# A change to a kernel

A Trainium2 kernel in raw Bass. Each change is traced through the code before it is run; then its result is given, and at the end why.

## The inputs

From the reference program:

~~~python
D_MODEL = 1024
BATCH = 1
SEQ = 1024
DEPTH = 2
CHUNK = 64
N_A = DEPTH // 2
N_B = DEPTH - N_A
HEAD_DIM = 64
H_A = D_MODEL // HEAD_DIM
D_ATT = H_A * HEAD_DIM
Q_BLOCK = 128
H_B = D_MODEL // HEAD_DIM
KV_B = 4
GROUP_B = H_B // KV_B
WINDOW = 128
N_WIN_CHUNKS = WINDOW // CHUNK
D_FF = 2816
CONV_W = 3
EPS = 1e-6
NEG = -1e30
kernel_name = "yoco_fox_swa_sink_convffn_adaln"
_drawn_inputs = setup_inputs
def setup_inputs(seed: int = 0) -> dict:
    key = jax.random.key(seed)
    ks = jax.random.split(key, 24)
    D = D_MODEL
    nrm = jax.random.normal
    f32 = jnp.float32
    return {
        "x": nrm(ks[0], (BATCH, SEQ, D), f32),
        "c": nrm(ks[1], (BATCH, D), f32),
        "ada_w": nrm(ks[2], (DEPTH, D, 6 * D), f32) * (0.5 * D ** -0.5),
        "ada_b": nrm(ks[3], (DEPTH, 6 * D), f32) * 0.02,
        "norm1_g": 1.0 + 0.02 * nrm(ks[4], (DEPTH, D), f32),
        "norm2_g": 1.0 + 0.02 * nrm(ks[5], (DEPTH, D), f32),
        "a_w_in": nrm(ks[6], (N_A, D, 3 * D_ATT + H_A), f32) * D ** -0.5,
        "a_b_f": 2.0 + 0.5 * nrm(ks[7], (N_A, H_A), f32),
        "a_w_o": nrm(ks[8], (N_A, D_ATT, D), f32) * D_ATT ** -0.5,
        "kv_ada_w": nrm(ks[9], (D, 2 * D), f32) * (0.5 * D ** -0.5),
        "kv_ada_b": nrm(ks[10], (2 * D,), f32) * 0.02,
        "kv_norm_g": 1.0 + 0.02 * nrm(ks[11], (D,), f32),
        "kv_w": nrm(ks[12], (D, 2 * KV_B * HEAD_DIM), f32) * D ** -0.5,
        "b_w_q": nrm(ks[13], (N_B, D, H_B * HEAD_DIM), f32) * D ** -0.5,
        "b_sinks": nrm(ks[14], (N_B, H_B), f32),
        "b_w_o": nrm(ks[15], (N_B, H_B * HEAD_DIM, D), f32) * (H_B * HEAD_DIM) ** -0.5,
        "ffn_w_up": nrm(ks[16], (DEPTH, D, 2 * D_FF), f32) * D ** -0.5,
        "ffn_conv_w": nrm(ks[17], (DEPTH, CONV_W, 2 * D_FF), f32) * CONV_W ** -0.5,
        "ffn_conv_b": nrm(ks[18], (DEPTH, 2 * D_FF), f32) * 0.02,
        "ffn_w_down": nrm(ks[19], (DEPTH, D_FF, D), f32) * D_FF ** -0.5,
        "final_g": 1.0 + 0.02 * nrm(ks[20], (D,), f32),
    }
def setup_inputs(seed=0):
    import zlib
    import numpy as np
    out = dict(_drawn_inputs(seed))
    spreads = {}
    factors = {'norm1_g': 8.0,
     'norm2_g': 6.618,
     'kv_ada_b': 8.0,
     'kv_norm_g': 8.0,
     'b_sinks': 4.38,
     'ffn_conv_b': 7.198,
     'final_g': 2.937}
    for name, (base, spread) in spreads.items():
        noise = np.random.default_rng([zlib.crc32(name.encode()), seed]).standard_normal(out[name].shape)
        drawn = base * np.exp(spread * noise) if base else spread * noise
        out[name] = __import__('jax').numpy.asarray(drawn.astype(out[name].dtype))
    for name, factor in factors.items():
        out[name] = (out[name] * factor).astype(out[name].dtype)
    return out
~~~

## The kernel

This version passes the check below. Parts that the changes do not touch are left out, as marked.

~~~python
from contextlib import ExitStack
import numpy as np
import concourse.bass as bass
from concourse import mybir
F32 = mybir.dt.float32
F32R = mybir.dt.float32r
ALU = mybir.AluOpType
ACT = mybir.ActivationFunctionType
P = 128
D = 1024
S = 1024
HALF = 512
# ... lines 13 to 27 left out
W_Q_B = W_KV + 4
W_OUT_B = W_Q_B + 8
W_FFN[1] = W_OUT_B + 8
W_TILES = W_FFN[1] + 3 * FT
RAW = 2
SPL = 3
M_SH1, M_SC1, M_G1, M_SH2, M_SC2, M_G2 = (8 * i for i in range(6))
M_L1 = 48
M_KV = 96
G_N1, G_N2, G_KV, G_FIN = 0, 16, 32, 40
TASKS = [(0, kb) for kb in range(4)] + [(1, kb) for kb in range(8)]
NT = len(TASKS)
LAG = 3
NP = 4
MAXIMA = [(i, 0) for i in range(8)] + [(i, 1) for i in range(4, 8)]
NM = len(MAXIMA)
MAX_V = [0, 0, 0, 3, 3, 3, 3, 0]
MAX_K = (1, 4, 7)
MAX_T = [2, 1, 1, 1, 1, 1, 1, 2, 2, 0, 0, 0]
V_EARLY = 3
V_TASK = 4 * NT - V_EARLY
PREFACE = 16
FILL = [2] * 16 + [1] * 24 + [2] * 4
FILL_FIRST = [1] * 40 + [2] * 4
# ... lines 52 to 58 stand in the diff
X_EARLY = {28: 0, 30: 1}
ADA_EARLY = 27
CB_EARLY = 34
ROWS_EARLY = (38, 40, 43, 45)
OUT_A_BESIDE = {25: (0,), 28: (1,), 31: (2,), 34: (3,), 37: (4,), 40: (5,), 44: (6,)}
PAIRS = FT
NORMAL = 2
PRODUCTS = [("A11", "B11", 3), ("A12", "B21", 0), ("S1", "T1", 1), ("S2", "T2", 3), ("S4", "B22", 1),
            ("A22", "T4", 2), ("S3", "T3", 3)]
T_AT = {"T1": 0, "T3": 1, "T2": 2, "T4": 3}
BLOCKS = 4 * NORMAL + 9 * (PAIRS - NORMAL) + 4
AHEAD = 2
G2_EARLY = 8
def ada_steps(p):
    if 4 <= p < 20:
        return 8 * (p - 4), 8, int(p < 12), p < 12
    return 128, 0, 0, False
def pair_block(p):
    return 4 * p if p < NORMAL else 4 * NORMAL + 9 * (p - NORMAL)
def pair_tile(p):
    return 2 * p if p < NORMAL else 2 * NORMAL + 3 * (p - NORMAL)
def last_block_of(t):
# ... lines 81 to 125 left out
def program(nc, x_t, c_row, ada_t, mod_b, gains, w_stream, w_f, b_f, sinks, conv, ident, mask,
            stair, alibi, out_t):
    ctx = ExitStack()
    with ctx:
# ... lines 130 to 135 left out
        H = at("H", [P, KT, 2, S], F32R, 0)
        Hf = at("Hf", [P, KT, 2, S], F32, 0)
# ... lines 138 to 292 left out
        o_in = [sem(f"o_in{k}") for k in range(KT)]
        st_hi = sem("st_hi")
        st_lo = sem("st_lo")
        o_hi = sem("o_hi")
        o_lo = sem("o_lo")
# ... lines 298 to 340 left out
        qB_lo = sem("qB_lo")
# ... lines 342 to 350 left out
        def block_at(layer, b, part, lo=0, hi=HALF):
# ... lines 352 to 362 left out
        def hid_at(it, s, part):
            if it == FT // 2 - 1:
                return TB[:, 2, part, 2 * s:2 * s + 2, :]
            return H[:, 2 * s:2 * s + 2, part, HALF:S]
# ... lines 367 to 376 left out
        def q_bank(hp, hh):
            return 6 + hh if hp else hh
        block = ctx.enter_context(nc.Block())
        @block.sync
        def _(sp):
# ... lines 382 to 400 left out
            for pos in range(3, W_TILES):
# ... lines 402 to 405 left out
                if pos == W_OUT_A + 4:
                    for pr in range(KT - 2):
# ... lines 408 to 411 left out
                        sp.dma_start(Hf[:, pr, 1], dO[pr]).then_inc(o_in[pr], 16)
                if pos == W_OUT_B + 4:
                    sp.wait_ge(qB_ps, 16)
                    sp.wait_ge(st_lo, STAGED)
                    for k in range(STAGED):
                        for part, src in enumerate((KSB, KLB)):
                            sp.dma_start(H[:, k, part].bitcast(F32), src[:, k, 0:S].bitcast(F32)).then_inc(o_in[k], 16)
# ... lines 419 to 430 left out
        def _(pool):
            def split(pos, u, raw_value, free):
# ... lines 433 to 435 left out
                if pos > 2:
                    pool.tensor_tensor(pace[:, 0:1], one_s[:], one_s[:], ALU.mult)
                    for q in range(0, 1024, 256):
                        last = pool.tensor_scalar(w_spl[:, u % SPL, 0, q:q + 256], w_raw[:, u % RAW, q:q + 256], 1.0, 1.0,
                                                  ALU.mult, ALU.mult)
# ... lines 441 to 444 left out
                for q in range(0, 1024, 256):
                    last = pool.tensor_tensor(w_spl[:, u % SPL, 1, q:q + 256], w_raw[:, u % RAW, q:q + 256],
                                              w_spl[:, u % SPL, 0, q:q + 256].bitcast(F32), ALU.subtract)
                last.then_inc(w_ready, 1)
            def split_vg(pos):
# ... lines 450 to 453 left out
                for k in range(4):
                    last = pool.tensor_tensor(lo[:, k], raw[:, k], hi[:, k].bitcast(F32), ALU.subtract)
# ... lines 456 to 484 left out
            def ffn(layer):
                w0, n0 = W_FFN[layer], BLOCKS * layer
                def low(b, src):
                    pool.wait_ge(b_hi, n0 + b + 1)
                    for q in (0, 256):
                        last = pool.tensor_tensor(block_at(layer, b, 1, q, q + 256), src[:, q:q + 256],
                                                  block_at(layer, b, 0, q, q + 256).bitcast(F32), ALU.subtract)
# ... lines 492 to 498 left out
                for p in range(NORMAL):
                    halves = [(0, 0), (1, 0), (0, 1), (1, 1)] if p == 0 else [(0, 0), (0, 1), (1, 0), (1, 1)]
                    for i, (gv, half) in enumerate(halves):
# ... lines 502 to 507 left out
                        pool.tensor_scalar(block_at(layer, b, 0), raw_at(layer, t, half), 1.0, 1.0, ALU.mult,
                                           ALU.mult).then_inc(b_hi, 1)
                        low(b, raw_at(layer, t, half))
                for p in range(NORMAL, PAIRS):
# ... lines 512 to 517 left out
                    blocks(S3f[:], a11, a21, ALU.subtract)
# ... lines 519 to 522 left out
                    blocks(a11, a21, a11, ALU.subtract)
                    pool.wait_ge(s_sum, n + 3)
                    blocks(a12, a12, a11, ALU.subtract)
# ... lines 526 to 537 left out
            for pr in range(KT - 1):
                pool.wait_ge(o_in[pr], 16)
                for q in range(0, S, 256):
                    last = pool.tensor_scalar(H[:, pr, 0, q:q + 256], Hf[:, pr, 1, q:q + 256], 1.0, 1.0, ALU.mult, ALU.mult)
                last.then_inc(o_hi, 1)
                pool.wait_ge(o_hi, pr + 1)
                for q in range(0, S, 256):
                    last = pool.tensor_tensor(H[:, pr, 1, q:q + 256], Hf[:, pr, 1, q:q + 256],
                                              H[:, pr, 0, q:q + 256].bitcast(F32), ALU.subtract)
                last.then_inc(o_lo, 1)
# ... lines 548 to 555 left out
                    pool.wait_ge(ss_done, SS_0[n] + 6 * h + m - 1)
                for q in (0, 256):
                    last = pool.tensor_tensor(ss[:, h * HALF + q:h * HALF + q + 256], first[:, q:q + 256],
                                              sq_at(n, m, h)[:, q:q + 256], ALU.add)
                last.then_inc(ss_done, 1)
            ffn(0)
            tile(W_KV)
            for m in range(1, 7):
                add_squares(2, m, 0)
            for m in range(1, 4):
                add_squares(2, m, 1)
            tile(W_KV + 1)
            for m in range(4, 7):
                add_squares(2, m, 1)
            def stage(k):
                pool.wait_ge(o_in[k], 16 * 2)
                for q in range(0, S, 256):
                    last = pool.tensor_scalar(KSB[:, k, q:q + 256], KLB[:, k, q:q + 256].bitcast(F32), 1.0, 1.0,
                                              ALU.mult, ALU.mult)
                last.then_inc(st_hi, 1)
                pool.wait_ge(st_hi, k + 1)
                for q in range(0, S, 256):
# ... lines 578 to 587 stand in the diff
                    add_squares(4, m, h)
        @block.tensor
        def _(pe):
            def product(dst, stat, mov, ks=range(KT), release=0):
                for k in ks:
                    for a, b in ((0, 0), (0, 1), (1, 0)):
                        last = pe.matmul(dst, stat(k, a), mov(k, b), start=(k == 0 and a + b == 0),
                                         stop=(k == KT - 1 and a == 1))
                        if release:
                            last.then_inc(w_used, release)
                            release = 0
                return last
            def h_cols(lo, n):
                return lambda k, part: H[:, k, part, lo:lo + n]
            def w_tile(u):
                return lambda k, part: w_spl[:, u % SPL, part, k * P:k * P + P]
            def over_partitions(src, first, last_one):
                for hh in range(2):
                    last = pe.matmul(bank(hh), ones[:], src[:, hh * HALF:hh * HALF + HALF], start=first, stop=last_one)
                last.then_inc(sum_ps, 1)
            def square_sum(n, h):
                at_end = n == 4 and h == 1
# ... lines 610 to 625 left out
            for k in range(KT):
                pe.wait_ge(h_lo, k + 1)
                for tt in range(8):
                    for a, b in ((0, 0), (0, 1), (1, 0)):
                        last = pe.matmul(bank(tt, 0, 272), H[:, k, a, tt * P:tt * P + P], wvg[:, k, b, :],
# ... lines 631 to 666 left out
            def v_step(g, tt, between=True):
# ... lines 668 to 674 left out
                for k in range(KT):
                    last = product(bank(6 + tt % 2, 0, 256), lambda k, a: H[:, k, a, tt * P:tt * P + P],
# ... lines 677 to 752 left out
                low = V[:, kb, hl // 2, 3 + e:5 + e, :].rearrange("p a b -> p (a b)")
                slot = n_task % NP
                pe.matmul(dst, high, PH[slot][:, 0:n], start=(kb == 0), stop=False, skip_group_check=True)
                pe.matmul(dst, low, PH[slot][:, 0:n], start=False, stop=False, skip_group_check=True)
                pe.matmul(dst, high, PL[slot][:, 0:n], start=False, stop=(kb >= 4 * c),
                          skip_group_check=True).then_inc(pv_ps, 1)
            def staged_cols(lo):
                return lambda k, part: (KSB, KLB)[part][:, k, lo:lo + HALF]
            def out_step(layer, m, k, release=0):
                early = layer and m == 0 and k < STAGED
                if layer and m == 1 and k < STAGED:
                    pe.wait_ge(o_in[k], 16 * 4)
                for hh in range(2):
                    last = product(bank(4 + 2 * ((m + 1) % 2) + hh), w_tile([W_OUT_A, W_OUT_B][layer] + m),
                                   staged_cols(hh * HALF) if early else h_cols(hh * HALF, HALF), [k],
                                   release=release * (hh == 0))
                if k == KT - 1:
                    last.then_inc(wo_ps, 1)
            def out_first(layer, ks):
                for k in ks:
                    if k == 0:
                        pe.wait_ge(w_ready, tile_order([W_OUT_A, W_OUT_B][layer]) + 1)
                        if layer:
                            pe.wait_ge(qB_lo, 16)
                        else:
                            pe.wait_ge(qk_lo, 64)
                    if layer and k < STAGED:
                        pe.wait_ge(st_lo, k + 1)
                    else:
                        pe.wait_ge(o_lo, (8 - STAGED) * layer + k + 1)
                    out_step(layer, 0, k, int(k == 0) * layer)
            for c in range(NM):
                maximum(0, c)
                if c < 4:
                    qk_step(3, 2 * c, int(c == 0))
                    qk_step(3, 2 * c + 1)
                else:
                    for i in (2 * c - 8, 2 * c - 7):
                        qk_step(4 + i // KT, i % KT, int(i == 0))
            turn_max(0)
            for g in range(NG):
                for tt in range(V_EARLY, 8) if g else ():
                    v_step(g, tt)
                    if tt < V_EARLY + LAG:
                        value(g - 1, 4 * NT - LAG + tt - V_EARLY)
                for T in range(4 * NT):
                    hl, t = T // NT, T % NT
                    score(g, T)
                    if T >= LAG:
                        value(g, T - LAG)
                    maxima = list(maxima_at(MAX_T, t)) if hl < 3 else []
                    steps = qk_steps(g, T)
                    while maxima or steps:
                        if maxima:
                            maximum(4 * g + hl + 1, maxima.pop(0))
                        if steps:
# ... lines 809 to 813 left out
                    if g == NG - 1:
                        out_first(0, OUT_A_BESIDE.get(T, ()))
            for T in range(4 * NT - LAG, 4 * NT):
                value(NG - 1, T)
            def out_tile(layer, m):
                pe.wait_ge(w_ready, tile_order([W_OUT_A, W_OUT_B][layer] + m) + 1)
# ... lines 820 to 823 left out
            def out_last(layer):
                for h in range(2):
                    for m in (LAST, LAST + 1):
                        if h == 0:
                            pe.wait_ge(w_ready, tile_order([W_OUT_A, W_OUT_B][layer] + m) + 1)
                            pe.wait_ge(wo_ev, 10 * layer + m - 1)
                        for k in range(KT):
                            last = product(bank(4 + 2 * ((m + 1) % 2) + h), w_tile([W_OUT_A, W_OUT_B][layer] + m),
# ... lines 832 to 836 left out
            def out_two(layer, ks):
                out_first(layer, ks)
                pe.wait_ge(w_ready, tile_order([W_OUT_A, W_OUT_B][layer] + 1) + 1)
# ... lines 840 to 847 left out
            def ffn(layer):
# ... lines 849 to 862 left out
                def first_pair():
                    for h in range(2):
                        for k in range(KT):
# ... lines 866 to 868 left out
                            for gv in range(2):
                                for x, y in ((0, 0), (0, 1), (1, 0)):
                                    last = pe.matmul(bank(2 * gv + h), block_at(layer, 2 * (k // 4) + gv, x, k % 4 * P,
                                                                                k % 4 * P + P),
                                                     H[:, k, y, half_of(h)], start=(k == 0 and x + y == 0),
# ... lines 874 to 883 left out
                def second_pair():
                    for gv in range(2):
                        for k in range(KT):
# ... lines 887 to 889 left out
                            for hh in range(2):
                                last = three(bank(4 + 2 * gv + hh), b, k % 4,
                                             lambda y: H[:, k, y, hh * HALF:hh * HALF + HALF], k == 0, k == KT - 1,
# ... lines 893 to 896 left out
                def seven(p):
                    n = strassen_count(layer, p)
                    pe.wait_ge(cv2, 2 * FT * layer + (2 if p == NORMAL else 2 * p))
                    for i, (name, right, b) in enumerate(PRODUCTS):
# ... lines 901 to 909 left out
                        for k in range(4):
                            if right in T_AT:
                                mov = lambda y: TB[:, k, y, T_AT[right], :]
                            else:
                                k0, h0 = 4 * (right[1] == "2"), HALF * (right[2] == "2")
                                mov = lambda y: H[:, k0 + k, y, h0:h0 + HALF]
# ... lines 916 to 971 left out
            for h in range(2):
                for kv, k in [(0, 0), (0, 1), (1, 0), (1, 1)] + [(i % 2, i // 2) for i in range(4, 2 * KT)]:
# ... lines 974 to 977 left out
                    for a, b in ((0, 0), (0, 1), (1, 0)):
                        last = pe.matmul(bank(2 * kv + h), w_tile(W_KV + kv)(k, a), H[:, k, b, half_of(h)],
# ... lines 980 to 986 left out
            for k in range(KT):
                if k % 4 == 0:
                    pe.wait_ge(w_ready, tile_order(W_KV + 2 + k // 4) + 1)
                for tt in range(8):
                    for a, b in ((0, 0), (0, 1), (1, 0)):
                        last = pe.matmul(bank(4 + tt // 2, tt % 2 * 256, tt % 2 * 256 + 256),
                                         H[:, k, a, tt * P:tt * P + P],
                                         w_spl[:, (W_KV + 2 + k // 4) % SPL, b, (k % 4) * 256:(k % 4) * 256 + 256],
                                         start=(k == 0 and a + b == 0 and tt % 2 == 0),
                                         stop=(k == KT - 1 and a == 1), skip_group_check=True)
                        if k % 4 == 0 and tt + a + b == 0:
                            last.then_inc(w_used, 1 if k else 2)
                last.then_inc(vk_ps, 1)
            def q_quarter(hp, qd):
                if qd == 0:
                    pe.wait_ge(w_ready, tile_order(W_Q_B + hp) + 1)
                if qd % 2 == 0 and 2 * hp + qd // 2 >= 2:
                    pe.wait_ge(qB_lo, 2 * hp + qd // 2 - 1)
                for k in range(4 * (qd % 2), 4 * (qd % 2) + 4):
                    if hp == 0 and qd < 2:
                        pe.wait_ge(h_lo, H_0[3] + k + 1)
                    last = product(bank(q_bank(hp, qd // 2)), w_tile(W_Q_B + hp), h_cols(qd // 2 * HALF, HALF), [k],
                                   release=int(qd == 0 and k == 0))
                if qd % 2:
# ... lines 1011 to 1018 stand in the diff
                    n = 4 * qd + j
                    q = QB[:, hp % 2, n, :, :].rearrange("p e q -> p (e q)")
                    pe.matmul(bank(u % 2, j * P, j * P + P), q, KSB[:, hp // 2, n * CH:n * CH + P],
                              start=True, stop=False)
                    last = pe.matmul(bank(u % 2, j * P, j * P + P), q, KLB[:, hp // 2, n * CH:n * CH + P],
                                     start=False, stop=True)
                last.then_inc(sB_ps, 1)
            def turn_b(u):
                pe.wait_ge(pB, u + 1)
                if u >= 2:
                    pe.wait_ge(ptB_lo, u - 1)
                for j in range(4):
                    last = pe.transpose(bank(2 + u % 2, j * P, j * P + P), PB[u % 3][:, j, :], id_f[:])
                last.then_inc(tB_ps, 1)
            def values_b(u):
                hp, qd = u // 4, u % 4
                g = hp // 2
                pe.wait_ge(ptB_lo, u + 1)
                if u >= 2:
                    pe.wait_ge(o_addB, 2 * (u - 1))
                for j in range(4):
                    n = 4 * qd + j
# ... lines 1041 to 1046 left out
            for qd in range(4):
                q_quarter(0, qd)
            pe.wait_ge(kb_lo, 8)
            q_quarter(1, 0)
            for u in range(35):
# ... lines 1052 to 1061 left out
                out_first(1, OUT_BESIDE.get(u, ()))
# ... lines 1063 to 1069 left out
        def _(act):
# ... lines 1071 to 1075 left out
            def vg_high(pos):
                act.wait_ge(raw_in[pos], 16)
                nc.scalar.activation(wvg[:, 4 * pos:4 * pos + 4, 0, 0:256], w_raw[:, pos, :].rearrange("p (k n) -> p k n", n=256),
                                     ACT.Copy).then_inc(w_hi, 1)
# ... lines 1080 to 1114 left out
            def modulate(hn, used=None):
                sh = MODS[hn][2]
                for k in range(KT):
# ... lines 1118 to 1127 left out
                    nc.scalar.activation(H[:, k, 0], src, ACT.Identity, scale=a, bias=b).then_inc(h_hi, 1)
                    if hn == 0 and k == 5:
                        act.wait_ge(raw_in[0], 32)
                        nc.scalar.activation(w_spl[:, 2, 0], w_raw[:, 0], ACT.Copy).then_inc(w_hi, 1)
            def modulated(hn, k, h):
# ... lines 1133 to 1138 left out
                nc.scalar.activation(H[:, k, 0, half_of(h)], tn_at(hn, k, h), ACT.Identity, scale=a, bias=b
# ... lines 1140 to 1176 left out
            nc.scalar.activation(id_r[:], id_f[:], ACT.Copy)
            act.wait_ge(gate_in, 48)
            nc.scalar.activation(mask_r[:], mask_f[:], ACT.Copy)
            nc.scalar.activation(wvg[:, :, 0, 256:272], wf_raw[:], ACT.Copy).then_inc(const_r, 1)
# ... lines 1181 to 1191 left out
            def qk_high(n, e):
# ... lines 1193 to 1196 left out
                if is_k:
                    nc.scalar.activation(KS[pp][64:128, e, cols], rows, ACT.Copy)
                    nc.scalar.activation(KS[pp][0:64, e, cols], rows, ACT.Copy).then_inc(qk_hi, 1)
                else:
                    nc.scalar.activation(QM[pp][0:64, e, cols], rows, ACT.Copy, scale=QSCALE)
                    nc.scalar.activation(QS[pp][0:64, e, cols], rows, ACT.Copy, scale=QSCALE).then_inc(qk_hi, 1)
            def v_high(g, j):
# ... lines 1204 to 1207 left out
                nc.scalar.activation(V[:, tt, :, 0:3:2, :], bank(b, 0, 256).rearrange("p (a e d) -> p a e d", a=2, e=2),
                                     ACT.Copy).then_inc(v_hi, 1)
# ... lines 1210 to 1218 left out
            def high_task(g, T):
# ... lines 1220 to 1222 left out
                nc.scalar.activation(PH[n_task % NP][:, 0:n], PF[n_task % NP][:, 0:n], ACT.Copy).then_inc(p_hi, 1)
# ... lines 1224 to 1273 left out
            for g in range(NG):
# ... lines 1275 to 1282 left out
                for T in range(4 * NT):
# ... lines 1284 to 1299 left out
                    if g == NG - 1:
# ... lines 1301 to 1304 left out
                        if T == LOAD_6:
                            for e in range(2):
                                act.wait_ge(o_out[e], 16 * (KT - 1))
                            act.dma_start(Hf[:, KT - 2, 1], dO[KT - 2]).then_inc(o_in[KT - 2], 16)
# ... lines 1309 to 1312 left out
            nc.scalar.activation(H[:, 7, 0, 0:HALF], O_st[:, 0:HALF], ACT.Copy)
# ... lines 1314 to 1316 left out
            nc.scalar.activation(H[:, 7, 0, HALF:S], O_st[:, HALF:S], ACT.Copy).then_inc(o_hi, 1)
            act.wait_ge(cbo_in, 16)
            nc.scalar.activation(pair(2), cbO[:], ACT.Copy).then_inc(cbo_ps, 1)
# ... lines 1320 to 1328 left out
            def ffn(layer):
                n0, d0 = BLOCKS * layer, 96 * layer
                def t_high(kk, which):
                    act.wait_ge(tt_f, 12 * layer + 3 * kk + (1 if which == 0 else 3))
                    nc.scalar.activation(TB[:, kk, 0, 2 * which:2 * which + 2, :], (T13, T24)[which][:],
                                         ACT.Copy).then_inc(tt_hi, 1)
                def block_high(p, i):
# ... lines 1336 to 1351 left out
                    nc.scalar.activation(block_at(layer, b, 0), src, ACT.Copy).then_inc(b_hi, 1)
# ... lines 1353 to 1357 left out
                def u_copy_of(p, i, dst, b, sums):
# ... lines 1359 to 1361 left out
                    nc.scalar.activation(dst[:], bank(b), ACT.Copy).then_inc(u_copy, 1)
# ... lines 1363 to 1373 left out
                def high(it, s):
# ... lines 1375 to 1379 left out
                    nc.scalar.activation(hid_at(it, s, 0), cV[:, s].rearrange("p (a b) -> p a b", a=2),
                                         ACT.Copy).then_inc(hid_hi, 1)
# ... lines 1382 to 1488 left out
            for i, n in enumerate((0, 2, 1, 3)):
                act.wait_ge(kb_ps, i + 1)
                for e in range(2):
# ... lines 1492 to 1494 left out
                    nc.scalar.activation(KSB[64:128, gk, cols], rows, ACT.Copy)
                    last = nc.scalar.activation(KSB[0:64, gk, cols], rows, ACT.Copy)
# ... lines 1497 to 1499 left out
            for b in range(4):
                nc.scalar.activation(VB[:, 2 * b:2 * b + 2, :, 0, :],
                                     bank(4 + b).rearrange("p (t h d) -> p t h d", t=2, h=4),
                                     ACT.Copy).then_inc(kb_hi, 1)
# ... lines 1504 to 1506 left out
            act.dma_start(VBs[0:64, 1:8].bitcast(F32), VB[64:128, 0:7].bitcast(F32)).then_inc(vs_in, 16)
            def q_high(hp, hh):
                act.wait_ge(qB_ps, 2 * hp + hh + 1)
                for e in range(2):
                    rows = bank(q_bank(hp, hh))[64 * e:64 * e + 64].rearrange("p (n q) -> p n q", q=CH)
                    last = nc.scalar.activation(QB[0:64, hp % 2, 8 * hh:8 * hh + 8, e, :], rows, ACT.Copy,
                                                scale=QSCALE)
                last.then_inc(qB_hi, 1)
            q_high(0, 0)
            q_high(0, 1)
            def send_pair(hp):
                act.wait_ge(o_addB, 8 * hp + 8)
                for e in range(2):
                    act.dma_start(dO[hp, 64 * e:64 * e + 64, :], O_stB[hp % 2][64 * e:64 * e + 64]
                                  ).then_inc(o_outB[hp % 2][e], 16)
            def stage_load(k):
                act.wait_ge(sB_ps, 8 * k + 8)
                for e in range(2):
                    act.wait_ge(o_outB[k % 2][e], 16 * (k // 2 + 1))
                act.dma_start(KLB[:, k, 0:S].bitcast(F32), dO[k]).then_inc(o_in[k], 16)
            def load_pair(k):
                if k == STAGED:
                    act.wait_ge(qB_ps, 16)
# ... lines 1530 to 1538 stand in the diff
            for u in range(35):
                if 2 <= u <= 33:
                    v = u - 2
                    act.wait_ge(tB_ps, v + 1)
                    if v >= 2:
                        act.wait_ge(pvB_ps, v - 1)
                    nc.scalar.activation(PTB[v % 2][:, 0], bank(2 + v % 2), ACT.Copy).then_inc(ptB_hi, 1)
                if u >= 7 and u % 4 == 3 and u < 31:
                    send_pair(u // 4 - 1)
                if u >= 3:
                    v = u - 3
                    act.wait_ge(pvB_ps, v + 1)
                    for e in range(2):
                        if 2 * v + e >= 2:
                            act.wait_ge(o_addB, 2 * v + e - 1)
                        src = bank(4 + v % 2)[64 - 64 * e:128 - 64 * e].rearrange("p (n e q) -> p n e q", e=2, q=CH)
                        nc.scalar.activation(O_tmpB[64 * e:64 * e + 64], src[:, :, e, :], ACT.Copy).then_inc(o_tmpB, 1)
                if u < 32:
                    hp = u // 4
                    act.wait_ge(mB, u + 1)
                    for j in range(4):
                        nc.scalar.activation(PB[u % 3][:, j, :], PB[u % 3][:, j, :], ACT.Exp,
                                             bias=nmB[:, u % 2, j:j + 1], accum_out=dnB[:, u % 2, j:j + 1])
                    nc.scalar.activation(esB[:, u % 2], nmB[:, u % 2], ACT.Exp,
                                         bias=sink_s[:, hp:hp + 1]).then_inc(expB, 1)
                if u < 27 and u % 2 == 0:
                    q_high((u + 1) // 4 + 1, (u + 1) % 4 // 2)
                if u in STAGE_LOADS:
# ... lines 1567 to 1574 stand in the diff
            last_high(7, 0)
            last_high(7, 1)
            for j in range(4):
                act.dma_start(X[:, 2 * j:2 * j + 2], dX.rearrange("k p s -> p k s")[
                    :, 2 * j:2 * j + 2]).then_inc(x_in[j], 16)
            for m in range(LAST):
                out_square(1, m)
            last_squares(1, 4)
            ffn(1)
            logs()
            for h in range(2):
                for m in range(8):
                    down_square(1, m, h)
                    if h == 1 and m == 3:
                        root(4, 0)
            root(4, 1)
        @block.vector
        def _(dve):
            V_ = nc.vector
            def add_squares(n, m, h=None):
                half = slice(0, S) if h is None else half_of(h)
                if h is None:
# ... lines 1597 to 1607 left out
            def coefficients(hn):
                gc, sc, _ = MODS[hn]
                V_.scalar_tensor_tensor(coef[:, 8 * hn:8 * hn + 8], mods[:, sc:sc + 8], 1.0, gain[:, gc:gc + 8],
                                        ALU.add, ALU.mult)
            def scaled(hn, k):
                if k >= 2:
                    dve.wait_ge(h_hi, H_0[hn] + k - 1)
                V_.tensor_tensor(tn[:, k % 2], X[:, k], rstd[:], ALU.mult).then_inc(t_done, 1)
            def low(hn, k):
                dve.wait_ge(h_hi, H_0[hn] + k + 1)
                V_.tensor_tensor(H[:, k, 1], hf[:, k % 2], H[:, k, 0].bitcast(F32), ALU.subtract).then_inc(h_lo, 1)
            def half_scaled(hn, k, h):
# ... lines 1620 to 1626 left out
                V_.tensor_tensor(tn_at(hn, k, h), X[:, k, half_of(h)], (rstdF if hn in (1, 4) else rstd)[:, half_of(h)],
                                 ALU.mult).then_inc(t_done, 1)
            def half_low(hn, k, h):
                dve.wait_ge(h_hi, H_0[hn] + 8 * h + k + 1)
                V_.tensor_tensor(H[:, k, 1, half_of(h)], hf_at(hn, k, h), H[:, k, 0, half_of(h)].bitcast(F32),
                                 ALU.subtract).then_inc(h_lo, 1)
# ... lines 1633 to 1638 left out
            def row_dot(raw, cb, begin, col):
                V_.tensor_tensor_reduce(raw, raw, cb, 1.0, begin, ALU.mult, ALU.add, col).then_inc(ada_step, 1)
# ... lines 1641 to 1645 left out
            for k in range(1, KT, 2):
# ... lines 1647 to 1649 left out
                V_.tensor_tensor(sqD[:, k // 2 % 2], X[:, k], X[:, k], ALU.mult).then_inc(sq_dve, 1)
            dve.wait_ge(cact_done, 1)
            dve.wait_ge(gain_in, 32)
            def first_mods(kt):
# ... lines 1654 to 1657 left out
                V_.scalar_tensor_tensor(coef[:, kt:kt + 1], mods[:, M_SC1 + kt:M_SC1 + kt + 1], 1.0,
                                        gain[:, G_N1 + kt:G_N1 + kt + 1], ALU.add, ALU.mult)
# ... lines 1660 to 1664 left out
            V_.tensor_tensor(wvg[:, :, 1, 256:272], wf_raw[:], wvg[:, :, 0, 256:272].bitcast(F32),
                             ALU.subtract).then_inc(vg_in, 1)
# ... lines 1667 to 1679 left out
            def v_low(g, j):
                b, tt = (6 + j % 2, j) if g else ((4 + j) % 8, (4 + j) % 8)
                dve.wait_ge(v_hi, 8 * g + j + 1)
                V_.tensor_tensor(V[:, tt, :, 3:6:2, :], bank(b, 0, 256).rearrange("p (a e d) -> p a e d", a=2, e=2),
                                 V[:, tt, :, 0:3:2, :].bitcast(F32), ALU.subtract).then_inc(v_lo, 1)
# ... lines 1685 to 1689 left out
            V_.scalar_tensor_tensor(za[:], zb[:], -1.0, zb[:], ALU.mult, ALU.max).then_inc(z_v, 1)
# ... lines 1691 to 1696 left out
            V_.tensor_tensor(lf[:], zb[:], zl[:], ALU.subtract).then_inc(z_v, 1)
            for j in range(2, 8):
                v_low(0, j)
            def qk_low(n, e):
# ... lines 1701 to 1704 left out
                if is_k:
                    V_.tensor_tensor(KL[pp][0:64, e, cols], rows, KS[pp][0:64, e, cols].bitcast(F32),
                                     ALU.subtract).then_inc(qk_lo, 1)
                else:
                    V_.scalar_tensor_tensor(QS[pp][64:128, e, cols], rows, QSCALE, QS[pp][0:64, e, cols].bitcast(F32),
                                            ALU.mult, ALU.subtract).then_inc(qk_lo, 1)
# ... lines 1711 to 1720 left out
            def negate_max(h):
# ... lines 1722 to 1725 left out
                V_.tensor_scalar(nm[:, 0:8].bitcast(F32R), m[:, 0:8], -1.0, None, ALU.mult).then_inc(nm_done, 1)
                dve.wait_ge(nm_done, 3 * h + 2)
                V_.scalar_tensor_tensor(nm[:, 8:16], m[:, 0:8], -1.0, nm[:, 0:8], ALU.mult,
                                        ALU.subtract).then_inc(nm_done, 1)
            def max_rows(h):
                dve.wait_ge(mt_ps, h + 1)
                for c in range(2):
                    V_.tensor_tensor(QM[h // 2 % 2][64:80, h % 2, half_of(c)].rearrange("p (i q) -> p i q", i=4),
                                     bank(0, 0, P)[0:16][:, None, :].to_broadcast([16, 4, P]),
                                     sel[0:16, 4 * c:4 * c + 4, None].to_broadcast([16, 4, P]), ALU.mult
                                     ).then_inc(m_rows, 1)
            def low_task(g, T):
# ... lines 1738 to 1740 left out
                V_.tensor_tensor(PL[n_task % NP][:, 0:n], PF[n_task % NP][:, 0:n], PH[n_task % NP][:, 0:n].bitcast(F32),
                                 ALU.subtract).then_inc(p_lo, 1)
            def normalize(chunk):
# ... lines 1744 to 1748 left out
                V_.tensor_tensor(O_st[64 * e:64 * e + 64, c * HALF:c * HALF + HALF], bank(2 + chunk % 2)[64 * e:64 * e + 64],
                                 rec[64 * c:64 * c + 64, :], ALU.mult).then_inc(o_add, 1)
# ... lines 1751 to 1762 left out
            V_.tensor_scalar(negFT[:].rearrange("p a b -> p (a b)"), bank(2, 0, P), -1.0, None,
                             ALU.mult).then_inc(z_v, 1)
# ... lines 1765 to 1816 left out
            dve.wait_ge(o_hi, 8)
            V_.tensor_tensor(H[:, 7, 1], O_st[:], H[:, 7, 0].bitcast(F32), ALU.subtract).then_inc(o_lo, 1)
            def out_proj(layer):
                n, hn = 1 + 2 * layer, [1, 4][layer]
                gc = M_G1 + M_L1 * layer
                def residual(m, h=None):
# ... lines 1823 to 1825 left out
                    V_.scalar_tensor_tensor(X[:, m, half], pair(b) if h is None else bank(b + h), mods[:, gc + m:gc + m + 1],
                                            X[:, m, half], ALU.mult, ALU.add).then_inc(wo_ev, 1)
# ... lines 1828 to 1863 left out
            def ffn(layer):
                d0, gc = 96 * layer, M_G2 + M_L1 * layer
                def t_sums(kk):
# ... lines 1867 to 1869 left out
                    V_.tensor_tensor(T13[:], TBf[:, kk, 0, 1:4:2, :], TBf[:, kk, 0, 0:2, :], ALU.subtract).then_inc(tt_f, 1)
                    dve.wait_ge(tt_f, f + 1)
                    V_.tensor_tensor(T24[:, 0], TBf[:, kk, 0, 3, :], T13[:, 0], ALU.subtract).then_inc(tt_f, 1)
                    dve.wait_ge(tt_f, f + 2)
                    V_.tensor_tensor(T24[:, 1], T24[:, 0], TBf[:, kk, 0, 2, :], ALU.subtract).then_inc(tt_f, 1)
                    for i, t in enumerate((T13, T24)):
                        dve.wait_ge(tt_hi, 8 * layer + 2 * kk + i + 1)
                        V_.tensor_tensor(TB[:, kk, 1, 2 * i:2 * i + 2, :], t[:], TB[:, kk, 0, 2 * i:2 * i + 2, :].bitcast(F32),
                                         ALU.subtract).then_inc(tt_lo, 1)
                def taps(p, gv, src):
# ... lines 1880 to 1882 left out
                    V_.scalar_tensor_tensor(dst[:, 1:S], src[:, 0:S - 1], par[:, col, 1:2], dst[:, 1:S], ALU.mult,
                                            ALU.add).then_inc(cv1, 1)
                    dve.wait_ge(cv1, ut + 1)
                    V_.scalar_tensor_tensor(dst[:, 2:S], src[:, 0:S - 2], par[:, col, 0:1], dst[:, 2:S], ALU.mult,
                                            ALU.add).then_inc(cv2, 1)
                def gated(p):
                    dve.wait_ge(silu_done, FT * layer + p + 1)
                    dve.wait_ge(cv2, 2 * (FT * layer + p) + 2)
                    V_.tensor_tensor(cV[:, p % 2], cV[:, p % 2], cG[:], ALU.mult).then_inc(prod, 1)
                def low_part(it, s):
                    dve.wait_ge(hid_hi, FT * layer + 2 * it + s + 1)
                    V_.tensor_tensor(hid_at(it, s, 1), cV[:, s].rearrange("p (a b) -> p a b", a=2),
                                     hid_at(it, s, 0).bitcast(F32), ALU.subtract).then_inc(hid_lo, 1)
                def sum_of(p, i, copies, b, op, kept):
                    dve.wait_ge(up_ps, up_count(layer, p, i))
                    dve.wait_ge(u_copy, 4 * strassen_count(layer, p) + copies)
                    if op == ALU.subtract:
# ... lines 1900 to 1902 left out
                def residual(it, m):
# ... lines 1904 to 1906 left out
                    V_.scalar_tensor_tensor(X[:, m], pair(4 + 2 * (m % 2)), mods[:, gc + m:gc + m + 1], X[:, m],
                                            ALU.mult, ALU.add).then_inc(dn_ev, 1)
                def last_residual(m, h):
# ... lines 1910 to 1912 left out
                    V_.scalar_tensor_tensor(X[:, m, half_of(h)], bank(4 + m % 4), mods[:, gc + m:gc + m + 1],
                                            X[:, m, half_of(h)], ALU.mult, ALU.add).then_inc(dn_ev, 1)
# ... lines 1915 to 1937 left out
                for p in range(NORMAL, PAIRS):
# ... lines 1939 to 1964 left out
                    sum_of(p, 6, 4, 2, ALU.subtract, sU)
# ... lines 1966 to 2002 left out
            for i, n in enumerate((0, 2, 1, 3)):
                dve.wait_ge(kb_hi, i + 1)
                for e in range(2):
                    gk = 2 * (n // 2) + e
                    cols = slice(PAD + n % 2 * HALF, PAD + n % 2 * HALF + HALF)
                    last = V_.tensor_tensor(KLB[0:64, gk, cols], bank(n)[64 * e:64 * e + 64],
                                            KSB[0:64, gk, cols].bitcast(F32), ALU.subtract)
                last.then_inc(kb_lo, 1)
            for k in range(KT):
                low(3, k)
            for b in range(4):
                dve.wait_ge(kb_hi, 4 + b + 1)
                V_.tensor_tensor(VB[:, 2 * b:2 * b + 2, :, 1, :],
                                 bank(4 + b).rearrange("p (t h d) -> p t h d", t=2, h=4),
                                 VB[:, 2 * b:2 * b + 2, :, 0, :].bitcast(F32), ALU.subtract).then_inc(kb_lo, 1)
            dve.wait_ge(h_hi, H_0[4])
            V_.memset(VBs[0:64, 0].bitcast(F32), 0.0)
            def q_low(hp, hh):
                dve.wait_ge(qB_hi, 2 * hp + hh + 1)
                ch = slice(8 * hh, 8 * hh + 8)
                for e in range(2):
                    rows = bank(q_bank(hp, hh))[64 * e:64 * e + 64].rearrange("p (n q) -> p n q", q=CH)
                    last = V_.scalar_tensor_tensor(QB[64:128, hp % 2, ch, e, :], rows, QSCALE,
                                                   QB[0:64, hp % 2, ch, e, :].bitcast(F32), ALU.mult, ALU.subtract)
                last.then_inc(qB_lo, 1)
            q_low(0, 0)
            q_low(0, 1)
            dve.wait_ge(bias_in, 16)
            def last_low(k, h):
                dve.wait_ge(o_hi, 8 + 6 - STAGED + 2 * (k - 6) + h + 1)
                last = V_.tensor_tensor(H[:, k, 1, half_of(h)], O_stB[k % 2][:, half_of(h)],
# ... lines 2034 to 2042 stand in the diff
                    dve.wait_ge(sB_ps, u + 1)
                    if u >= 3:
                        dve.wait_ge(tB_ps, u - 2)
                    for j in range(4):
                        if u % 4 == 0 and j == 0:
                            V_.memset(PB[u % 3][:, 0, 0:CH], NEG)
                            last = V_.tensor_tensor_reduce(PB[u % 3][:, j, CH:P], bank(b, CH, P), bias_s[:, hp, CH:P],
                                                           1.0, NEG, ALU.add, ALU.max, mxB[:, b, j:j + 1])
                        else:
                            last = V_.tensor_tensor_reduce(PB[u % 3][:, j, :], bank(b, j * P, j * P + P), bias_s[:, hp, :],
                                                           1.0, NEG, ALU.add, ALU.max, mxB[:, b, j:j + 1])
                    last.then_inc(sB_read, 1)
                    dve.wait_ge(sB_read, u + 1)
                    V_.tensor_scalar(nmB[:, b], mxB[:, b], sink_s[:, hp:hp + 1], -1.0, ALU.max, ALU.mult).then_inc(mB, 1)
                if u <= 27 and u % 2:
                    q_low(u // 4 + 1, u % 4 // 2)
                if 1 <= u <= 32:
                    v = u - 1
                    b = v % 2
                    dve.wait_ge(expB, v + 1)
                    V_.tensor_tensor(dnB[:, b], dnB[:, b], esB[:, b], ALU.add).then_inc(dB, 1)
                    dve.wait_ge(dB, 2 * v + 1)
                    V_.reciprocal(rdB[:, b], dnB[:, b]).then_inc(dB, 1)
                    dve.wait_ge(dB, 2 * v + 2)
                    V_.tensor_tensor(PB[v % 3][:], PB[v % 3][:], rdB[:, b, :, None].to_broadcast([P, 4, P]),
                                     ALU.mult).then_inc(pB, 1)
                if 2 <= u <= 33:
                    v = u - 2
                    dve.wait_ge(ptB_hi, v + 1)
                    V_.tensor_tensor(PTB[v % 2][:, 1], bank(2 + v % 2), PTB[v % 2][:, 0].bitcast(F32),
                                     ALU.subtract).then_inc(ptB_lo, 1)
                if u >= 3:
                    v = u - 3
                    if v % 4 == 0 and v >= 8:
                        for e in range(2):
                            dve.wait_ge(o_outB[v // 4 % 2][e], 16 * (v // 8))
                    dve.wait_ge(o_tmpB, 2 * v + 2)
                    for e in range(2):
                        src = bank(4 + v % 2)[64 * e:64 * e + 64].rearrange("p (n e q) -> p n e q", e=2, q=CH)
# ... lines 2082 to 2089 stand in the diff
            out_proj(1)
            ffn(1)
            for h in range(2):
                dve.wait_ge(rs_done, 1 + 2 * 3 + h + 1)
                for k in range(KT):
                    V_.scalar_tensor_tensor(Y[:, k, half_of(h)], X[:, k, half_of(h)], gain[:, G_FIN + k:G_FIN + k + 1],
                                            rstd[:, half_of(h)], ALU.mult, ALU.mult).then_inc(y_done, 1)
INPUTS = ["x_t", "c_row", "ada_t", "mod_b", "gains", "w_stream", "w_f", "b_f", "sinks", "conv",
          "ident", "mask", "stair", "alibi"]
def layout(i):
    f = np.float32
    a = {k: np.asarray(v) for k, v in i.items()}
    def stationary(w, m):
        return w[:, m * P:m * P + P].reshape(KT, P, P).transpose(1, 0, 2).reshape(P, 1024)
    def moving(w, n0):
        t = w[:, n0:n0 + 256].reshape(2, 4, P, 256).transpose(0, 2, 1, 3).reshape(2, P, 1024)
        return [t[0], t[1]]
    w_in = a["a_w_in"][0]
    wq, wk, wv = w_in[:, 0:D], w_in[:, D:2 * D], w_in[:, 2 * D:3 * D]
    tiles = []
    for g in range(NG):
        pair = [stationary(wq, 2 * g), stationary(wk, 2 * g)]
# ... lines 2112 to 2164 left out
~~~

## The check

Each version is built for the chip and then run in the instruction-level simulator with its race detector on. The run must end, and the outputs must be finite and agree with the reference within bounds. A version can fail by a data race, a semaphore race, a deadlock, NaN or inf, wrong values, a read of memory that it has not written, or a refusal by the build. The simulator fills memory that was never written with NaN and refuses most reads of bytes that still belong to an earlier tile.

## Change 1, to the kernel above

~~~diff
--- before.py
+++ after.py
@@ -52,7 +52,6 @@
 STAGED = 3
 STAGE_LOADS = {10: 0, 18: 1, 25: 2}
 PAIR_LOADS = {27: (3, 4), 29: (5,)}
-PAIR_SPLITS = {30: (3,), 31: (4,), 33: (5,)}
 OUT_BESIDE = {28: (0,), 29: (1,), 30: (2,), 31: (3,), 32: (4,), 34: (5,)}
 OUT_BEHIND = [6]
 LOAD_6 = 34
@@ -578,10 +577,23 @@
                     last = pool.tensor_tensor(KLB[:, k, q:q + 256], KLB[:, k, q:q + 256].bitcast(F32),
                                               KSB[:, k, q:q + 256].bitcast(F32), ALU.subtract)
                 last.then_inc(st_lo, 1)
+            def split_pair(k):
+                pool.wait_ge(o_in[k], 16 * 2)
+                for q in range(0, S, 256):
+                    last = pool.tensor_scalar(H[:, k, 0, q:q + 256], Hf[:, k, 1, q:q + 256], 1.0, 1.0, ALU.mult, ALU.mult)
+                last.then_inc(o_hi, 1)
+                pool.wait_ge(o_hi, 8 + k - STAGED + 1)
+                for q in range(0, S, 256):
+                    last = pool.tensor_tensor(H[:, k, 1, q:q + 256], Hf[:, k, 1, q:q + 256],
+                                              H[:, k, 0, q:q + 256].bitcast(F32), ALU.subtract)
+                last.then_inc(o_lo, 1)
             for pos in range(W_KV + 2, W_FFN[1]):
                 tile(pos)
                 if pos in (W_Q_B + 5, W_Q_B + 7, W_OUT_B + 1):
                     stage((W_Q_B + 5, W_Q_B + 7, W_OUT_B + 1).index(pos))
+                if pos == W_OUT_B + 1:
+                    for k in range(STAGED, 6):
+                        split_pair(k)
             ffn(1)
             for h in range(2):
                 for m in range(1, 7 - h):
@@ -1011,8 +1023,8 @@
                     last.then_inc(qB_ps, 1)
             def scores_b(u):
                 hp, qd = u // 4, u % 4
-                if qd == 0:
-                    pe.wait_ge(qB_lo, 2 * hp + 2)
+                if qd % 2 == 0:
+                    pe.wait_ge(qB_lo, 2 * hp + qd // 2 + 1 if hp else 2)
                 if u >= 2:
                     pe.wait_ge(sB_read, u - 1)
                 for j in range(4):
@@ -1530,9 +1542,6 @@
                 for e in range(2):
                     act.wait_ge(o_outB[k % 2][e], 16 * (k // 2 + 1))
                 act.dma_start(Hf[:, k, 1], dO[k]).then_inc(o_in[k], 16)
-            def pair_high(k):
-                act.wait_ge(o_in[k], 16 * 2)
-                nc.scalar.activation(H[:, k, 0], Hf[:, k, 1], ACT.Copy).then_inc(o_hi, 1)
             def last_high(k, h):
                 act.wait_ge(o_addB, 8 * k + 4 + 4 * h)
                 nc.scalar.activation(H[:, k, 0, half_of(h)], O_stB[k % 2][:, half_of(h)], ACT.Copy).then_inc(o_hi, 1)
@@ -1567,8 +1576,6 @@
                     stage_load(STAGE_LOADS[u])
                 for k in PAIR_LOADS.get(u, ()):
                     load_pair(k)
-                for k in PAIR_SPLITS.get(u, ()):
-                    pair_high(k)
                 if u == 34:
                     last_high(6, 0)
             last_high(6, 1)
@@ -2034,9 +2041,6 @@
                                         H[:, k, 0, half_of(h)].bitcast(F32), ALU.subtract)
                 if h:
                     last.then_inc(o_lo, 1)
-            def pair_low(k):
-                dve.wait_ge(o_hi, 8 + k - STAGED + 1)
-                V_.tensor_tensor(H[:, k, 1], Hf[:, k, 1], H[:, k, 0].bitcast(F32), ALU.subtract).then_inc(o_lo, 1)
             for u in range(35):
                 if u < 32:
                     b, hp = u % 2, u // 4
@@ -2082,8 +2086,6 @@
                         dst = O_stB[v // 4 % 2][64 * e:64 * e + 64, v % 4 * 256:v % 4 * 256 + 256].rearrange(
                             "p (n q) -> p n q", q=CH)
                         V_.tensor_tensor(dst, src[:, :, e, :], O_tmpB[64 * e:64 * e + 64], ALU.add).then_inc(o_addB, 1)
-                for k in PAIR_SPLITS.get(u, ()):
-                    pair_low(k)
             for k in (6, 7):
                 last_low(k, 0)
                 last_low(k, 1)
~~~

### Trace

1. Hunks in the diff's order.
 - Constants: `PAIR_SPLITS` is deleted.
 - Pool: `split_pair(k)` is added and run for k = 3, 4, 5 after `tile(W_OUT_B + 1)` and `stage(2)`. It touches `H[:, k, 0]`, `H[:, k, 1]` (seen as `Hf[:, k, 1]`), `o_in[k]`, `o_hi`, `o_lo`.
 - PE: `scores_b` waits on `qB_lo` at qd 0 and 2 with new values.
 - ACT: `pair_high` and its loop are deleted; `last_high` stays.
 - DVE: `pair_low` and its loop are deleted; `last_low` stays.

2. Deleted names. `PAIR_SPLITS` had printed users in the ACT and DVE loops, and both loops are removed. `PAIR_LOADS` remains, so ACT still issues `load_pair` for 3 and 4 at u=27 and for 5 at u=29.

3. Are the new Pool operands legal and written? Source and destination are all SBUF, and the form matches the layer-0 Pool loop over `pr`. The data comes from `act.dma_start(Hf[:, k, 1], dO[k]).then_inc(o_in[k], 16)`. Each of `o_in[3..5]` received 16 from the layer-0 SP load, so 32 is the full count of the second load. The Trainium skill's DMA page says the full count means all the data has landed. `H[:, k, 0]` was last read as modulated input by the Q matmuls. ACT waits `qB_ps` ≥ 16 at k == STAGED before any of these loads, so `o_in[k]` ≥ 32 also places Pool's write after those reads. The second loop subtracts in place, element by element, over equal ranges.

4. Does `scores_b` read Q values too early? It reads `QB[:, hp % 2, n]` with n = 4*qd + j.
 - hp=0, qd 0 and 2: wait 2, both halves. Banks 0 and 1 are also the hp=0 Q banks, so the full drain before scores is kept.
 - hp=1, qd=0 (u=4): wait 3. n is 0..3, then 4..7 at qd=1, all in half 0, which `q_low(1, 0)` finishes as increment 3.
 - hp=1, qd=2 (u=6): wait 4, half 1, `q_low(1, 1)`.
 - hp=7: waits 15 and 16.

 DVE runs `q_low(1, 0)` at u=1 and `q_low(1, 1)` at u=3, before its own waits for those scores. The later Q banks 6 and 7 are guarded separately in `q_quarter`. When ACT reaches `q_high(2, 0)` at u=4 it has waited `mB` ≥ 5, so scores 0..3 have finished reading that QB slot. This hunk holds.

5. Could Pool's new place hang? Pair 5 needs ACT to pass u=29, and PE asks for pair 3 only at u=31. Pool's tile W_OUT_B+1 needs the slot of W_Q_B+6, released by an early Q quarter. `stage(2)` needs the load made at u=25. None of these waits needs PE's u=31 step, so no cycle appears in the printed lines.

6. Count `o_hi`. Layer 0 gives 7 from Pool and 1 from ACT, so 8. In layer 1 Pool adds three (pairs 3, 4, 5) and ACT adds four, `last_high(6,0)`, `(6,1)`, `(7,0)`, `(7,1)`. Pool's waits are `8 + k - STAGED + 1`: 9, 10 and 11. Formerly ACT made all seven increments in queue order, so 11 could only mean that pairs 3 to 5 were done. Now two engines increment. Does anything order `last_high(6, 0)` behind Pool's third increment?

7. Follow ACT. `last_high(6, 0)` runs at u == 34 and waits `act.wait_ge(o_addB, 8 * k + 4 + 4 * h)` = 52, which DVE meets with v=25. Earlier in the same trip ACT waits `pvB_ps` ≥ 32, and then `o_addB` ≥ 61 and 62, met by the adds of v=30. DVE's loop no longer waits on `o_hi` at all. So the only route from Pool into ACT runs through PE and `pvB_ps`.

8. Follow PE. `out_first` waits `o_lo` ≥ 5 + k + 1: 9 for k=3 at u=31, 10 for k=4 at u=32, 11 for k=5 at u=34. The k=4 wait precedes `values_b(31)` on PE's queue if that call belongs to trip 34, where the ACT schedule places v=31. Pool's pairs 3 and 4 are then complete before `pvB_ps` reaches 32, and waits 9 and 10 are met only by Pool's own increments. The k=5 wait is in trip 34 itself. The call to `values_b` lies in lines left out, 1052 to 1061 or 1063 to 1069. `out_first` is printed after ten hidden lines of the loop body, which is where scores, turn, values and the quarters would fit. With that order the k=5 wait comes after `values_b(31)` and gives ACT no ordering. Were `values_b` behind it, the chain would close; the print does not settle it.

9. Run the interleaving. Pool has finished pairs 3 and 4: `o_hi` = 10. Pool issues the four `tensor_scalar` pieces of pair 5, the last carrying +1. Meanwhile ACT passes u=34 and `last_high(6, 0)` completes: `o_hi` = 11. Pool's `pool.wait_ge(o_hi, 11)` is met by ACT's increment instead of by pair 5's high part. The GPSIMD page says a Pool instruction's start is not gated by completion of the one before it, so queue order does not replace this wait.

10. DVE's waits are 12, 13, 14 and 15. At 12 the set may be three from Pool and one from ACT, or two and two. `last_low(6, 0)` needs only ACT's first, so its data is sound either way, but different increments can meet the wait.

11. `o_lo` has the same fault. Pool adds 9, 10, 11 and DVE adds one after `last_low(6, 1)`. With Pool at two pairs, ACT's four increments bring `o_hi` to 14, enough for DVE's 12 and 13. DVE then raises `o_lo` to 11, and PE's k=5 wait passes while `H[:, 5, 1]` may be unfinished. Previously DVE issued `pair_low(5)` ahead of `last_low(6, ·)` on one queue.

12. Weighing. Operands, load ordering and the finer `qB_lo` waits hold. The fault is the split of `o_hi`, and of `o_lo`, between engines with no printed edge from Pool's pair 5 to ACT's `last_high(6, 0)`. A data race on `H[:, 5]` is a possible consequence, but the ambiguous wait exists as such first. The forecast is a semaphore race, with the hidden place of `values_b` as the remaining doubt.

Verdict before the run: it fails with a semaphore race (chance of passing: 17 in 100).

### Result

The version failed with a semaphore race.

~~~text
SemaphoreRace: Activation (I-19702) increments semaphore 184:o_hi from 11 to 12 and is not ordered after Pool (I-2200)'s wait for it >= 11, which can be met by Pool (I-2198) (incremented it to 11) and also by this update: on hardware the wait may pass after either.
~~~

## Trying a fix

Steps 6 to 9 found it: Pool's wait for `o_hi` >= 11 is `split_pair(5)`'s, and Activation's 11-to-12 increment is likely `last_high(6, 0)`. Waiting there for Pool's `o_lo` 11 orders it after that wait and mends step 11's `o_lo` slip too.

~~~diff
--- before.py
+++ after.py
@@ -1578,4 +1578,5 @@
                     load_pair(k)
                 if u == 34:
+                    act.wait_ge(o_lo, 8 + 6 - STAGED)
                     last_high(6, 0)
             last_high(6, 1)
~~~

Pool raises `o_lo` to 11 after its wait for `o_hi` 11, so all four ACT increments now follow that wait. DVE's `last_low` follows ACT, so its `o_lo` increments follow Pool's three, and PE's wait for 11 is sound. The new risk is a deadlock, but pair 5 needs only ACT's load at u=29 and an earlier weight slot. A fault hidden behind the first, in left-out lines, is the remaining doubt. Chance of passing: 86 in 100.

The patched version passed the check.

The run confirms that the added wait clears the reported race and brings no deadlock; the patched version was not run on a chip. It cures the fault, but with more order than the data need: ACT's `last_high` copies read nothing of pair 5, yet now wait for its split. Two semaphores raised by Pool alone, one for Pool's own wait and one for PE's waits on pairs 3 to 5, with the other counts lowered to match, would avoid that; the first alone would leave the `o_lo` slip. "needs only ACT's load at u=29" is false: pairs 3 and 4 and `stage(2)`, with their loads, come first. No run tested the `o_lo` slip alone.

## Why change 1 failed

An increment that a wait did not count is safe when ordered after that wait, or after the increments it counted; the message shows ACT's ordered after neither. Before the change ACT alone made the seven layer-1 increments of `o_hi`, in queue order.

A chip could be harmed (not run): with pair 5 late, DVE's increment can bring `o_lo` to 11 as in step 11, and PE may read an unfinished `H[:, 5, 1]`. The GPSIMD page's warning concerns different cores; here the partitions match.

The trace in hindsight. The forecast was right, by the right cause: step 6's count and step 9's interleaving decided it.
Step 7: "the only route from Pool into ACT runs through PE and `pvB_ps`" is false. PE also raises `tB_ps`, which ACT awaits up to 32 at u=33.
Step 9: "queue order does not replace this wait" does not follow from the page cited there. The page demands a wait where a different core wrote the partitions; these are the same.
Step 8 rested on left-out lines for `values_b`. The message settles that nothing there orders ACT's update behind Pool's wait.
Step 11's second fault, on `o_lo`, recounts correctly: 8 + 2 + 4 = 14, then 8 + 2 + 1 = 11. The message does not name it.

To carry over. When work moves to another engine but keeps raising the same counting semaphore, list for each wait every increment that can make up its count, and find the edge that keeps the other engine's increments behind that wait, or behind the increments it counts.
